# A change to a kernel

A Trainium2 kernel in raw Bass. Each change is traced through the code before it is run; then its result is given, and at the end why.

## The inputs

From the reference program:

~~~python
D_MODEL = 1024
BATCH = 1
SEQ = 256
DEPTH = 1
HEAD_DIM = 64
BLK = 128
NEG_INF = -1e30
SWA_WINDOW = 128
A_Q_HEADS = 4
A_KV_HEADS = 2
A_GROUP = A_Q_HEADS // A_KV_HEADS
A_COLS = (A_Q_HEADS + 2 * A_KV_HEADS) * HEAD_DIM
DILATED_PAIRS = ((128, 1), (512, 4), (2048, 16))
B_N_GROUPS = len(DILATED_PAIRS)
B_HEADS_PER_GROUP = 4
B_HEADS = B_N_GROUPS * B_HEADS_PER_GROUP
B_COLS = 3 * B_HEADS * HEAD_DIM
SEQ_ALIGN = BLK * max(d for _, d in DILATED_PAIRS)
C_HEADS = 8
C_NOPE = 64
C_ROPE = 32
C_V = 64
Q_LORA = 256
KV_LORA = 128
ROPE_THETA = 10000.0
C_COLS = Q_LORA + KV_LORA + C_ROPE
N_IN = A_COLS + B_COLS + C_COLS
D_MIX = A_Q_HEADS * HEAD_DIM + B_HEADS_PER_GROUP * HEAD_DIM + C_HEADS * C_V
N_BUCKETS = 32
MAX_DISTANCE = 2048
N_BIAS_HEADS = A_Q_HEADS + B_HEADS
N_GROUPS = 4
EXPERTS_PER_GROUP = 8
N_EXPERTS = N_GROUPS * EXPERTS_PER_GROUP
TOP_K = 2
D_EXPERT = 256
ROW_BLK = 256
DEEPNORM_ALPHA = (2 * DEPTH) ** 0.25
DEEPNORM_BETA = (8 * DEPTH) ** -0.25
def setup_inputs(seed=0):
    out = dict(first_inputs(seed))
    for name, value in second_inputs(seed + 1).items():
        if name != "x":
            out[name + "_2"] = value
    return out
def setup_inputs(seed=0):
    import zlib
    import numpy as np
    out = dict(_drawn_inputs(seed))
    spreads = {}
    factors = {'sinks': 7.357,
     'rel_bias': 2.99,
     'mla_q_norm': 4.641,
     'b_route_group': 4.45,
     'gqa_q_norm_2': 8.0,
     'gqa_k_norm_2': 8.0,
     'mem_norm_2': 8.0,
     'diff_lambda_2': 2.882,
     'diff_subln_2': 8.0,
     'b_route_expert': 2.982}
    for name, (base, spread) in spreads.items():
        noise = np.random.default_rng([zlib.crc32(name.encode()), seed]).standard_normal(out[name].shape)
        drawn = base * np.exp(spread * noise) if base else spread * noise
        out[name] = __import__('jax').numpy.asarray(drawn.astype(out[name].dtype))
    for name, factor in factors.items():
        out[name] = (out[name] * factor).astype(out[name].dtype)
    return out
~~~

## The kernel

This version passes the check below. Parts that the changes do not touch are left out, as marked.

~~~python
import math
from contextlib import ExitStack
import numpy as np
import concourse.bass as bass
from concourse import mybir
F32 = mybir.dt.float32
BF16 = mybir.dt.bfloat16
F32R = mybir.dt.float32r
I32 = mybir.dt.int32
ALU = mybir.AluOpType
ACT = mybir.ActivationFunctionType
X = mybir.AxisListType.X
P = 128
T = 256
D = 1024
KC = D // P
COLS = 256
SLOT = KC * COLS
RING = 12
# ... lines 20 to 22 left out
A_HEADS, B_HEADS, B_GROUPS, C_HEADS = 4, 4, 3, 8
# ... lines 24 to 27 left out
A_COLS, B_COLS = 512, 2304
# ... lines 29 to 32 left out
EXPERTS = GROUPS * PER_GROUP
# ... lines 34 to 36 left out
AT_ONCE = 4
PLACES = P // AT_ONCE
BUNCHES = EXPERTS // AT_ONCE
ROUNDS = T // PLACES
ABSENT = -1024.0
LAYERS = 2
# ... lines 43 to 50 left out
CONST = {}
# ... lines 52 to 56 left out
def constants():
# ... lines 58 to 92 left out
    for g, dil in enumerate(DILATIONS):
        at = A_HEADS + g * B_HEADS
# ... lines 95 to 97 left out
ITEMS = (["c_q", "c_kv", "a_q", "a_kv"]
         + [f"b_{x}{g}" for g in range(B_GROUPS) for x in "qkv"]
         + [f"w_out{s}" for s in range(4)])
FIRST_EXPERT = len(ITEMS)
# ... lines 102 to 120 stand in the diff
MIXERS_RING = 5
MEM_AT = 3
PIECES = {f"bunch{b}_{k}": 2 for b in range(BUNCHES) for k in range(GATE_UP)}
def slot_of(n):
    if n < FIRST_EXPERT:
        return n % MIXERS_RING
    return EXPERT_SLOTS[n - FIRST_EXPERT] if n < FIRST2 else (n - FIRST2) % MIXERS_RING
def bunch_item(b, j):
    return FIRST_EXPERT + PER_BUNCH * b + j
def all_loaded(n):
    return 16 * sum(PIECES.get(ITEMS[m], 1) for m in range(n + 1) if slot_of(m) == slot_of(n))
TAKEN_BY_DVE = ("bias", "xt2", "y1", "logit", "logitT", "rank", "swap")
Y_ORDER = ((0, 0), (0, 1), (1, 0), (1, 1), (2, 0), (3, 0), (2, 1), (3, 1))
def schedule():
    turns = []
    jobs = [("xt", k) for k in range(4)] + [("bias",), ("cnat", 0), ("cnat", 1), ("vec",)]
    jobs += [("tile1", n) for n in range(4)]
    jobs += [("ct",), ("tile1", 4), ("ckt",), ("avn",), ("cq", 0, 0), ("cq", 0, 1), ("cq", 1, 0), ("cq", 1, 1)]
    jobs += [("tile1", 5)] + [("ck", k) for k in range(4)] + [("cv", 0), ("cv", 1)]
    jobs += [("tile1", 10)] + [("cqt", k) for k in range(4)] + [("tile1", 11)]
# ... lines 141 to 143 left out
        fill += [("tile1", 4 + 2 * g), ("tile1", 5 + 2 * g), ("tile1", 10 + 2 * g), ("tile1", 11 + 2 * g),
                 ("bv", g, 0), ("bv", g, 1)]
    steps = [("A", 0, h) for h in range(A_HEADS)] + [("C", 0, h) for h in range(C_HEADS)]
    for n, s in enumerate(steps):
        turns.append((fill[n:n + 1], s))
    for h in range(B_HEADS):
        turns.append((fill[12 + h:13 + h], ("B", 0, h)))
    turns += [([], None), ([], None)]
    jobs = [("y1", s, tt) for s, tt in Y_ORDER]
    jobs += [("x1t", k) for k in range(4)] + [("logit",), ("logitT",), ("rank",)]
# ... lines 154 to 161 stand in the diff
                jobs.append(("swap", l, n - 1))
        turns.append((jobs, None))
        steps = ([("D", l, h) for h in range(D_HEADS)] + [("G", l, h) for h in range(G_HEADS)]
                 + [("M", l, h) for h in range(M_HEADS)])
        tiles = [[6, 7], [8, 15], [16, 12], [13], [14], [17, 9], [18], [20], [19], [10], [22], [21], [23], [11], [], []]
        before, behind = ([[] for _ in range(len(steps) + 2)] for _ in range(2))
        before[0].append(("swap", l, 5))
        for n, own in enumerate(tiles):
            for t in own:
                if 12 <= t <= 15:
                    behind[n + 1].append(("hsq", l, t))
                    before[n + 2].append(("swap", l, t))
                if t in V_TILES:
# ... lines 175 to 180 stand in the diff
        turns.append(([("y2", l, s, tt) for s, tt in Y_ORDER], None))
    return turns
TURNS = schedule()
JOBS = [job for jobs, _ in TURNS for job in jobs]
JOB = {job: n for n, job in enumerate(JOBS)}
# ... lines 186 to 188 left out
STEPS = [s for _, s in TURNS if isinstance(s, tuple)]
STEP = {s: n for n, s in enumerate(STEPS)}
S_JOBS = {"A": 1, "B": 3, "C": 1, "D": 2, "G": 1, "M": 1}
T_JOBS = {"A": 1, "B": 3, "C": 1, "D": 1, "G": 1, "M": 1}
# ... lines 193 to 197 left out
    return STEPS[step] in (("A", 0, 0), ("D", 0, 0), ("D", 1, 0))
def outputs_together():
    groups = []
    for n, (kind, l, h) in enumerate(STEPS):
        if kind != "B" and h % 2:
            groups[-1].append(n)
        else:
            groups.append([n])
    return groups
OUTS = outputs_together()
OUT_OF = {n: g for g, steps in enumerate(OUTS) for n in steps}
LAST_OUT_1 = OUT_OF[STEP[("B", 0, B_HEADS - 1)]] + 1
# ... lines 210 to 215 stand in the diff
    if kind == "cnat":
        return ["c_q", "c_kv"]
    if kind == "tile1":
        n = job[1]
        return ["a_q"] if n < 2 else ["a_kv"] if n < 4 else [f"b_q{(n - 4) // 2}"] if n < 10 else [f"b_k{(n - 10) // 2}"]
    if kind == "bv":
# ... lines 222 to 226 left out
    if kind == "tile2":
# ... lines 228 to 236 left out
A_Q_TILES = (("tile1", 0), ("tile1", 1))
OF_TILES, OF_ITEMS = ("tile1", "tile2"), ("bv", "y1", "y2")
# ... lines 239 to 251 left out
    before = [UNIT_OWNER[u - UNITS] for u, owner in enumerate(UNIT_OWNER) if owner == split and u >= UNITS]
# ... lines 253 to 256 left out
OPENING = [SPLIT[("tile1", 0)]] + [SPLIT[("tile2", l, 0)] for l in range(LAYERS)]
# ... lines 258 to 280 left out
def build(nc, ins, out):
    ctx = ExitStack()
    with ctx:
# ... lines 284 to 295 left out
        xT = sb("xT", [P, KC * T])
        mixT = sb("mixT", [P, KC * T])
        const = sb("const", [P, N_CONST])
        x_nat = sb("x_nat", [P, 2 * D])
        tiles = sb("tiles", [P, TILES2 * T])
        v_nat = sb("v_nat", [P, 2048])
        q_c = sb("q_c", [P, C_HEADS * T])
        k_c = sb("k_c", [P, C_HEADS * T])
# ... lines 304 to 317 left out
        def bank(n):
            return psum[:, n, :]
# ... lines 320 to 322 left out
        ident, swap, headsum, before = c_("ident"), c_("swap"), c_("headsum"), c_("before")
        slots = ring[:, :].rearrange("p (s k n) -> p s k n", s=RING, k=KC)
        x2 = x_nat[:, :].rearrange("p (t d) -> p t d", t=2)
# ... lines 326 to 362 left out
        mem_nat = tiles[:, 2048:4096].rearrange("p (t d) -> p t d", t=2)
        mem4 = tiles[:, 2048:4096].rearrange("p (t k q) -> p t k q", t=2, k=KC)
        memT = [bias[:, 2048 * l:2048 * l + 2048].rearrange("p (k t) -> p k t", k=KC) for l in range(LAYERS)]
        mem_k = v_c[:, :].rearrange("p (l n t) -> p l n t", l=LAYERS, n=2)
        mem_v = v_nat[:, 1024:2048].rearrange("p (l t n) -> p l t n", l=LAYERS, t=2)
        places4 = tiles[:, 0:256].rearrange("p (t e s) -> p t e s", t=2, e=AT_ONCE)
        places2 = tiles[:, 0:256].rearrange("p (t s) -> p t s", t=2)
        weighed4 = tiles[:, 256:512].rearrange("p (t e s) -> p t e s", t=2, e=AT_ONCE)
        weighed2 = tiles[:, 256:512].rearrange("p (t s) -> p t s", t=2)
        backs = [tiles[:, 512:768], tiles[:, 1536:1792]]
        gate_e = tiles[:, 768:1024]
        hidden = tiles[:, 1024:1280]
        hiddenT = tiles[:, 1280:1536].rearrange("p (k s) -> p k s", k=2)
        y_e = v_nat[:, 0:1024]
# ... lines 377 to 383 stand in the diff
        xn2 = probs[:, 0:2048].rearrange("p (t d) -> p t d", t=2)
        x4 = x_nat[:, :].rearrange("p (t k q) -> p t k q", t=2, k=KC)
        used = [0]
# ... lines 387 to 437 left out
        loaded = [sem(f"loaded{s}") for s in range(EXPERT_RING)]
# ... lines 439 to 441 left out
        table_in, bias_out, bias_in, mem_in = sem("table_in"), sem("bias_out"), sem("bias_in"), sem("mem_in")
        bias_b_in = sem("bias_b_in")
        p_ready = sem("p_ready")
        p_act, p_dve = sem("p_act"), sem("p_dve")
# ... lines 446 to 449 left out
        normed, turned, turned_out = sem("normed"), sem("turned"), sem("turned_out")
# ... lines 451 to 453 left out
        ln_var, ln_rstd, ln_done = sem("ln_var"), sem("ln_rstd"), sem("ln_done")
        route_dif, route_exp, route_m, route_x = sem("route_dif"), sem("route_exp"), sem("route_m"), sem("route_x")
        chosen_done, routed = sem("chosen_done"), sem("routed")
        placed, gathered_ready, gathered_out = sem("placed"), sem("gathered_ready"), sem("gathered_out")
        back_ready, back_out = sem("back_ready"), sem("back_out")
        gu_half = sem("gu_half")
        gu_ready, gate_exped, hidden_done = sem("gu_ready"), sem("gate_exped"), sem("hidden_done")
# ... lines 461 to 479 left out
            order = [j[2] for j in JOBS if j[0] == "tile2" and j[1] == l and j[2] in GATE_TILES]
# ... lines 481 to 486 left out
        def _(sp):
            def source(name):
# ... lines 489 to 499 left out
                if name[:2] == "b_":
                    at = A_COLS + 768 * "qkv".index(name[2]) + 256 * int(name[3])
# ... lines 502 to 505 left out
                if name[:4] == "mem_":
                    at = 256 * "kv".index(name[4])
# ... lines 508 to 513 left out
            def load(n):
                name, s = ITEMS[n], slot_of(n)
                src = source(name)
                sp.dma_start(slots[:, s, :, 0:src.shape[2]], src).then_inc(loaded[s], 16)
            def used_up(n):
                if n in LAST_SPLIT:
                    sp.wait_ge(lows, LAST_SPLIT[n] + 1)
                else:
                    sp.wait_ge(p_ready, LAST_JOB[ITEMS[n]] + 1)
# ... lines 523 to 529 left out
            def free_for_experts(n):
                k = slot_of(n)
                earlier = [m for m in range(FIRST_EXPERT, n) if slot_of(m) == k]
                if earlier:
                    sp.wait_ge(*expert_done(earlier[-1]))
                elif k < MIXERS_RING:
                    used_up(max(m for m in range(FIRST_EXPERT) if slot_of(m) == k))
                elif k < RING - 1:
                    owners = {UNIT_OWNER[u] for u in range(units_before(OPENING[1])) if u % UNITS // 2 == (k - 5) % 3}
                    sp.wait_ge(p_ready, max(max(users(n)) for n in owners) + 1)
                elif k == K_C:
                    sp.wait_ge(scores, s_first(STEP[("C", 0, C_HEADS - 1)]) + 1)
                elif k == TILES_MID:
                    sp.wait_ge(scores, s_first(STEP[("B", 0, B_HEADS - 1)]) + 3)
                elif k in (BIAS_LOW, BIAS_HIGH):
# ... lines 545 to 550 stand in the diff
                    sp.wait_ge(p_ready, JOB[("y1", 3, 1)] + 1)
            def load_expert(n):
                free_for_experts(n)
                b, j = divmod(n - FIRST_EXPERT, PER_BUNCH)
                e = b * AT_ONCE + j % AT_ONCE
                to = expert_slot(n)
                if j < GATE_UP:
                    half = j // AT_ONCE
                    for m, name in enumerate(("w_expert_gate", "w_expert_up")):
                        w = ins[name][0, e].rearrange("(p k) n -> p k n", p=P)
                        sp.dma_start(to[:, SLOT // 2 * m:SLOT // 2 * m + SLOT // 2].rearrange("p (k n) -> p k n", n=DE),
                                     w[:, 4 * half:4 * half + 4, :]).then_inc(loaded[slot_of(n)], 16)
                else:
                    sp.dma_start(to, ins["w_expert_down"][0, e].rearrange("(p k) n -> p (k n)", p=P)
                                 ).then_inc(loaded[slot_of(n)], 16)
            sp.dma_start(ident, ins["const_table"][:, 0:P]).then_inc(const_in, 16)
            sp.dma_start(x2, ins["x"][0].rearrange("(t p) d -> p t d", p=P)).then_inc(x_in, 16)
            for n in range(FIRST_EXPERT):
# ... lines 569 to 571 left out
                if n == 2:
                    sp.dma_start(const[:, P:N_CONST], ins["const_table"][:, P:N_CONST]).then_inc(const_rest_in, 16)
                    sp.wait_ge(p_dve, taken(JOB[("bias",)]))
                    sp.dma_start(bias_dram, bias_sb).then_inc(bias_out, 16)
                if n == 3:
                    sp.dma_start(w_uq, ins["w_uq"][0].rearrange("(k p) n -> p k n", p=P)).then_inc(latent_in, 16)
                    sp.dma_start(w_ukv, ins["w_ukv"][0]).then_inc(latent_in, 16)
                if n == 4:
                    sp.wait_ge(bias_out, 16)
                    sp.dma_start(bias3[:, 0:A_HEADS, :], shifted_rows(0, A_HEADS)).then_inc(bias_in, 16)
            for n in range(FIRST_EXPERT, FIRST2):
                load_expert(n)
            sp.wait_ge(routed, 1)
            some = sp.value_load(flags[0:1, 112:113], min_val=0, max_val=1)
            with sp.If(some):
                with sp.Fori(0, ROUNDS - 1) as r:
                    with sp.Fori(0, BUNCHES) as g:
                        flag = sp.value_load(flags[0:1, bass.ds(r * BUNCHES + g, 1)], min_val=0, max_val=1)
                        with sp.If(flag):
                            n = sp.value_load(flags[0:1, bass.ds(r * BUNCHES + g + 56, 1)], min_val=0, max_val=55)
                            sp.wait_ge(y_ready, n * 2 + 2 * BUNCHES)
                            for e in range(AT_ONCE):
                                if e:
                                    sp.wait_ge(more_used, n * 6 + e)
# ... lines 596 to 598 left out
                            for e in range(AT_ONCE):
                                if e:
                                    sp.wait_ge(more_used, n * 6 + 3 + e)
                                sp.dma_start(more_d, ins["w_expert_down"][0, bass.ds(g * AT_ONCE + e, 1)].rearrange(
                                    "o (p k) n -> p (o k n)", p=P)).then_inc(more_down_in, 16)
            for n in range(FIRST2, len(ITEMS)):
                if n < FIRST2 + MIXERS_RING:
                    sp.wait_ge(*last_expert_use(slot_of(n)))
# ... lines 607 to 610 left out
            for tt in range(2):
                sp.wait_ge(x_done, 2 * LAYERS - 1 + tt)
                sp.dma_start(out2[:, tt, :], x2[:, tt, :]).then_inc(stored, 16)
            sp.wait_ge(stored, 32)
        @block.gpsimd
        def _(pool):
            def small_loads():
                def vec(at, n, src):
                    pool.dma_start(vec_rows[at:at + n, 0:src.shape[1]], src).then_inc(vec_in, 16)
# ... lines 620 to 623 left out
                for at, name in ((35, "diff_subln_2"), (37, "gqa_q_norm_2"), (39, "gqa_k_norm_2")):
                    for j in range(2):
                        pool.dma_start(vec_rows[at:at + 2, HD * j:HD * j + HD], ins[name]).then_inc(vec_in, 16)
                pool.dma_start(sink, ins["sinks"][0].partition_broadcast(P)).then_inc(small_in, 16)
                pool.dma_start(route_b[0:GROUPS, :], ins["b_route_group"].rearrange("o g -> g o")).then_inc(small_in, 16)
                pool.dma_start(route_b[GROUPS:GROUPS + EXPERTS, :],
                               ins["b_route_expert"].rearrange("o g e -> (g e) o")).then_inc(small_in, 16)
# ... lines 631 to 633 left out
            pool.dma_start(router[:, :, 0:GROUPS],
                           ins["w_route_group"][0].rearrange("(k p) n -> p k n", p=P)).then_inc(router_in, 16)
            for g in range(GROUPS):
                pool.dma_start(router[:, :, GROUPS + PER_GROUP * g:GROUPS + PER_GROUP * (g + 1)],
                               ins["w_route_expert"][0, g].rearrange("(k p) n -> p k n", p=P)).then_inc(router_in, 16)
            pool.wait_ge(bias_out, 16)
            pool.wait_ge(p_ready, JOB[("cv", 1)] + 1)
            pool.dma_start(bias3[:, A_HEADS:BIAS_HEADS, :], shifted_rows(A_HEADS, BIAS_HEADS - A_HEADS)
# ... lines 642 to 652 stand in the diff
                               ).then_inc(post_in, 16)
        @block.tensor
        def _(pe):
            def arrived(name):
                pe.wait_ge(loaded[slot_of(ITEM[name])], all_loaded(ITEM[name]))
            def product(dst, left, right, first, last):
# ... lines 659 to 680 left out
            def output_product(dst, job, phase):
                order = [k for a, b in MIX_PARTS[phase] for k in range(a, b)]
                waits = {a: mix_part(phase, n) for n, (a, b) in enumerate(MIX_PARTS[phase])}
                return natural_product(dst, job, mix_low3, order, waits if job[-2:] == (0, 0) else {})
            def from_act(job):
                pe.wait_ge(p_act, taken(JOB[job]))
# ... lines 687 to 699 left out
            def run(job, j):
# ... lines 701 to 727 left out
                elif kind == "tile1":
                    mm = turned_product(dst, job, 0)
                elif kind == "avn":
                    from_act(("tile1", 3))
# ... lines 732 to 776 left out
                elif kind == "mk":
                    l, n = job[1:]
                    pe.wait_ge(memT_out, KC // 2)
# ... lines 780 to 786 left out
                elif kind == "x1t":
                    pe.wait_ge(ln_done, 2)
# ... lines 789 to 815 left out
                elif kind == "tile2":
# ... lines 817 to 819 left out
                    from_act(("tile2", l, n))
# ... lines 821 to 824 left out
                    from_act(("tile2", l, n))
# ... lines 826 to 849 left out
                        from_act(("tile1", tile))
# ... lines 851 to 867 left out
                        from_act(("tile1", 10 + 2 * g + 1))
# ... lines 869 to 900 left out
                        from_act(("tile2", l, 20 + h // 2))
# ... lines 902 to 914 left out
            def run_turn(step):
# ... lines 916 to 918 left out
                for m in range(T_JOBS[kind]):
# ... lines 920 to 923 left out
                    if kind in "AC":
                        at = [0, P, 2 * P]
                    elif kind == "B":
                        at = [P * m, 3 * P + T * m, 3 * P + T * m + P]
                    else:
                        at = [0, T, P, T + P]
                    for c, a in enumerate(at):
                        mm = pe.transpose(dst[:, P * c:P * c + P], pr[:, a:a + P], ident)
                    mm.then_inc(turned, 1)
            def run_out(group):
                steps = OUTS[group]
                kind, l, h = STEPS[steps[0]]
                apart = kind == "B" and h > 0
                if group > apart:
                    pe.wait_ge(o_out, group - apart)
                if kind == "B":
                    from_act(("bv", B_GROUPS - 1, 1))
                elif kind == "A":
                    from_act(("avn",))
                elif kind == "C":
                    from_act(("cv", 1))
                elif kind == "D":
                    from_act(("vn", l, 6 + h // 2))
                elif kind == "G":
                    from_act(("vn", l, 16))
                def values(h, m):
                    if kind == "A":
                        return [va[:, tt, HD * (h // 2):HD * (h // 2) + HD] for tt in range(2)]
                    if kind == "B":
                        return [vb[:, tt, m, HD * h:HD * h + HD] for tt in range(2)]
                    if kind == "C":
                        return [vc3[:, tt, HD * h:HD * h + HD] for tt in range(2)]
                    if kind == "D":
                        return [v2[:, tt, h // 2, HD * (h % 2):HD * (h % 2) + HD] for tt in range(2)]
                    if kind == "G":
                        return [v2[:, tt, 3, HD * (h // 3):HD * (h // 3) + HD] for tt in range(2)]
                    return [mem_v[:, l, tt, HD * h:HD * h + HD] for tt in range(2)]
                for m in range(T_JOBS[kind]):
                    last = m == T_JOBS[kind] - 1
                    pe.wait_ge(turned_out, t_first(steps[-1]) + m + 1)
                    for tt in range(2):
                        for step in steps:
                            h = STEPS[step][2]
                            n = t_first(step) + m
                            o = bank(5)[HD * (h % 2):HD * (h % 2) + HD, 0:T]
                            pt = probsT[:, 512 * (n % 4):512 * (n % 4) + 512]
                            v = values(h, m)[tt]
                            if tt == 0:
                                mm = pe.matmul(o, v, pt[:, 0:T], start=(m == 0), stop=False)
                            elif kind in "ABC":
                                mm = pe.matmul(o[:, P:T], v, pt[:, T:T + P], start=False, stop=last)
# ... lines 975 to 993 stand in the diff
                                      hidden.rearrange("p (q k) -> p k q", k=2)[:, k, :], ident)
                mm.then_inc(hT_ready, 1)
            def add_back(back):
                for tt in range(2):
                    for half in range(2):
                        mm = pe.matmul(bank(2 * tt + half), back[:, P * tt:P * tt + P],
# ... lines 1000 to 1020 stand in the diff
                    pe.wait_ge(loaded[slot_of(n)], all_loaded(n))
                for half in range(2):
                    for k in range(2):
                        for e, n in enumerate(items):
                            a = D * k + 512 * half
                            mm = pe.matmul(bank((7, 5)[half])[PLACES * e:PLACES * e + PLACES, :],
# ... lines 1027 to 1032 left out
            def more_bunch(n):
# ... lines 1034 to 1036 left out
                pe.wait_ge(gathered_out, 2 * i + 2)
                for e in range(AT_ONCE):
                    pe.wait_ge(more_in, n * (32 * AT_ONCE) + 32 * (e + 1))
# ... lines 1040 to 1046 left out
                mm.then_inc(gu_ready, 1)
# ... lines 1048 to 1051 left out
                for e in range(AT_ONCE):
                    pe.wait_ge(more_down_in, n * (16 * AT_ONCE) + 16 * (e + 1))
# ... lines 1054 to 1061 left out
                    if e < AT_ONCE - 1:
                        mm.then_inc(more_used, 1)
                pe.wait_ge(y0_out, i + 1)
                pe.wait_ge(y1_out, i + 1)
                add_back(backs[0])
            def experts():
# ... lines 1068 to 1076 stand in the diff
                                      x2[:, m // 2, 512 * (m % 2):512 * (m % 2) + 512],
                                      start=True, stop=False, skip_group_check=True)
                    if b + 1 < BUNCHES:
# ... lines 1080 to 1089 left out
                    pe.wait_ge(back_out, min(b + 2, BUNCHES))
                    pe.wait_ge(gathered_out, 2 * min(b + 2, BUNCHES))
# ... lines 1092 to 1097 left out
                pe.wait_ge(memT_out, KC // 2)
                with pe.If(some):
                    with pe.Fori(0, ROUNDS - 1) as r:
                        with pe.Fori(0, BUNCHES) as g:
                            flag = pe.value_load(flags[0:1, bass.ds(r * BUNCHES + g, 1)], min_val=0, max_val=1)
                            with pe.If(flag):
                                n = pe.value_load(flags[0:1, bass.ds(r * BUNCHES + g + 56, 1)], min_val=0, max_val=55)
                                more_bunch(n)
                for b in range(4):
                    mm = pe.matmul(bank(b), zeros_b[:, 0:P], zeros_b[:, :], start=False, stop=True, skip_group_check=True)
# ... lines 1108 to 1123 stand in the diff
                    if not opens(step):
                        run_turn(step - 1)
                elif jobs == []:
# ... lines 1127 to 1134 left out
        def _(act):
# ... lines 1136 to 1141 left out
            act.dma_start(bucket_sb[:, 0:VALS], ins["const_bucket"]).then_inc(table_in, 16)
            act.dma_start(rel_sb, ins["rel_bias"]).then_inc(table_in, 16)
            act.dma_start(unseen_sb, ins["const_unseen"]).then_inc(table_in, 16)
            def take(job, j):
# ... lines 1146 to 1156 left out
                elif kind == "tile1":
# ... lines 1158 to 1193 left out
                elif kind == "tile2":
                    l, n = job[1:]
                    if 12 <= n <= 15:
                        act.activation(sq_tile(n), src[:, 0:T], ACT.Square).then_inc(squared, 1)
                        at = (37 if n < 15 else 39) + l
# ... lines 1199 to 1218 left out
            def gate_sigmoid(l, n):
                e = exp_tile(n)
                act.wait_ge(p_act, taken(JOB[("tile2", l, n)]))
                link(act.activation(e, e, ACT.Ln, bias=1.0))
                act.activation(e, e, ACT.Exp, scale=-1.0).then_inc(sigmoid, 1)
            def exps(step):
# ... lines 1225 to 1229 left out
                if step >= 2:
                    act.wait_ge(turned, t_first(step - 1))
# ... lines 1232 to 1260 left out
            def outs(group):
                h = STEPS[OUTS[group][0]][2]
                act.wait_ge(o_out, group)
                act.wait_ge(o_ready, group + 1)
                act.activation(mix3[:, h // 2, :], bank(5)[:, 0:T], ACT.Copy
                               ).then_inc(o_out, 1)
            def take_turned(step):
                kind = STEPS[step][0]
                w = 3 * P if kind in "ABC" else 4 * P
                for m in range(T_JOBS[kind]):
# ... lines 1271 to 1274 left out
                    act.wait_ge(turned, n + 1)
# ... lines 1276 to 1280 left out
            def layer_stats(n, tt):
                act.wait_ge(ln_var, 2 * n + tt + 1)
                inverse_root(ln_rs[:, tt:tt + 1], mv3[:, tt, 1:2], bias=eps5).then_inc(ln_rstd, 1)
            def start_layer(l, tt):
                if l == 0:
                    act.wait_ge(ln_done, 2 + tt + 1)
# ... lines 1287 to 1292 left out
            def high(n):
                item = item_split(n)
                act.wait_ge(loaded[slot_of(item)], all_loaded(item))
# ... lines 1296 to 1298 left out
            def x_high(phase, part):
                if phase == 0:
                    act.wait_ge(p_act, taken(JOB[("xt", 3)]))
                else:
                    act.wait_ge(p_dve, taken(JOB[("xt2", phase - 1, part // 2, part % 2)]))
# ... lines 1304 to 1319 left out
            def memory_turned(k):
                act.wait_ge(mem_turned, k + 1)
                for l in range(LAYERS):
                    for c in range(2):
                        at = 16 + 8 * l + 2 * k + c
# ... lines 1325 to 1327 left out
            def gathered_part(i, half, to):
                act.wait_ge(gathered_ready, 2 * i + half + 1)
                act.activation(to[:, 4 * half:4 * half + 4, :], bank(4 + half).rearrange("p (k s) -> p k s", k=4), ACT.Copy
                               ).then_inc(gathered_out, 1)
            def gate_exp(i):
                act.wait_ge(gu_ready, i + 1)
# ... lines 1334 to 1347 left out
            def experts():
# ... lines 1349 to 1365 left out
                with act.If(some):
                    with act.Fori(0, ROUNDS - 1) as r:
                        with act.Fori(0, BUNCHES) as g:
                            flag = act.value_load(flags[0:1, bass.ds(r * BUNCHES + g, 1)], min_val=0, max_val=1)
                            with act.If(flag):
                                n = act.value_load(flags[0:1, bass.ds(r * BUNCHES + g + 56, 1)], min_val=0, max_val=55)
                                more_bunch(n + BUNCHES)
# ... lines 1373 to 1388 stand in the diff
                for job in jobs:
# ... lines 1390 to 1399 stand in the diff
                    if job == ("tile1", 0):
                        act.wait_ge(c_sums, 1)
                        inverse_root(c_rs, c_sq).then_inc(c_rstd, 1)
                    if not BY_DVE[j]:
# ... lines 1404 to 1407 left out
                        if job[0] == "y2" and job[2] == 3:
                            l, tt = job[1], job[3]
                            act.wait_ge(y_sum, 2 * l + tt + 1)
                            inverse_root(y_rs[:, tt:tt + 1], y_ms[:, tt:tt + 1], 1.0 / D, eps6).then_inc(y_rstd, 1)
                        if job == ("y2", 0, 2, 1):
                            start_layer(1, 0)
                        if job == ("tile2", 0, 3):
                            act.wait_ge(lam_sum, 1)
                            act.activation(lam_e, lam_s, ACT.Exp).then_inc(lam_exp, 1)
                    elif job[:2] == ("y1", 3):
                        layer_stats(0, job[2])
                    elif job[0] == "logitT":
                        act.wait_ge(route_dif, 1)
                        act.activation(g_exp, g_dif, ACT.Exp).then_inc(route_exp, 1)
                        act.wait_ge(route_m, 1)
# ... lines 1423 to 1429 stand in the diff
                    if not opens(step):
                        take_turned(step - 1)
# ... lines 1432 to 1434 left out
                    if what[0] in "DG" and STEP[what] - STEP[("D", what[1], 0)] in (4, 6, 8):
                        n = (STEP[what] - STEP[("D", what[1], 0)]) // 2 - 2
                        act.wait_ge(o_out, OUT_OF[STEP[("D", what[1], 2 * n)]] + 1)
# ... lines 1438 to 1451 left out
        def _(dve):
# ... lines 1453 to 1521 left out
            def take(job, j):
# ... lines 1523 to 1550 left out
                elif kind == "swap":
# ... lines 1552 to 1556 left out
                    else:
                        dve.wait_ge(p_act, taken(JOB[("tile2", l, n)]))
# ... lines 1559 to 1574 left out
            def maxes(step):
# ... lines 1576 to 1580 left out
                if kind in "AB" and step >= 2:
                    dve.wait_ge(turned, t_first(step - 1))
# ... lines 1583 to 1649 left out
            def outs(group):
                kind, l, h = STEPS[OUTS[group][0]]
                chunk = {"A": 0, "B": 2, "C": 4, "D": 0, "G": 3, "M": 6}[kind] + h // 2
                dve.wait_ge(o_ready, group + 1)
                rows = slice(HD * (h % 2), HD * (h % 2) + HD) if kind == "B" else ALL
                src = bank(5)[rows, 0:T]
                if kind in "GM":
                    n = GATE_TILES[chunk]
                    if (kind, h) == ("G", 0):
                        dve.wait_ge(o_out, group)
                    dve.wait_ge(gate_silu, silu_nth(l, n))
                    dve.tensor_tensor(mix3[rows, chunk, :], src, tile3[rows, n, :], ALU.mult).then_inc(o_out, 1)
                else:
                    dve.tensor_copy(mix3[rows, chunk, :], src).then_inc(o_out, 1)
# ... lines 1664 to 1675 left out
            def scaled(n, tt):
                dve.wait_ge(ln_rstd, 2 * n + tt + 1)
                xs = x2[:, tt, :]
                dve.scalar_tensor_tensor(xs, xs, ln_rs[:, tt:tt + 1], ln_row[:, 1, :], ALU.mult, ALU.add
                                         ).then_inc(ln_done, 1)
# ... lines 1681 to 1745 left out
            def places(g, r, then):
# ... lines 1747 to 1749 left out
                else:
                    rk, gt = (a[:, :, bass.ds(g * AT_ONCE, AT_ONCE)] for a in (rank3, gates3))
                    at = CONST["places"][0] + PLACES
# ... lines 1753 to 1774 left out
            def more_bunch(n, g, r):
                i = n + BUNCHES
                at = [0]
                def mlink(ins_):
                    at[0] += 1
                    ins_.then_inc(moe_chain, 1)
                    dve.wait_ge(moe_chain, n * LINKS + at[0])
# ... lines 1782 to 1786 left out
            def experts():
# ... lines 1788 to 1791 left out
                for b in range(BUNCHES):
# ... lines 1793 to 1798 left out
                    if b == MEM_AT - 1:
                        dve.wait_ge(mem_in, 16)
                        link(rms(mem_sq[:, 0:1], mem_nat[:, 0, :], D, mem_junk, 1e-6))
                        rms(mem_sq[:, 1:2], mem_nat[:, 1, :], D, mem_junk, 1e-6).then_inc(mem_sum, 1)
# ... lines 1803 to 1861 left out
            def end_layer(l, tt):
                dve.wait_ge(p_act, taken(JOB[("y2", l, 3, tt)]))
                dve.tensor_reduce(y_ms[:, tt:tt + 1], y_sq[:, 4 * tt:4 * tt + 4], X, ALU.add).then_inc(y_sum, 1)
                link(gained(l, 3, tt))
                dve.wait_ge(y_rstd, 2 * l + tt + 1)
                dve.scalar_tensor_tensor(x2[:, tt, :], y_nat[:, tt, :], y_rs[:, tt:tt + 1], x2[:, tt, :],
# ... lines 1868 to 1873 stand in the diff
                    if step == 0:
                        dve.wait_ge(bias_in, 16)
                    if what == ("B", 0, 0):
                        dve.wait_ge(bias_b_in, 16)
# ... lines 1878 to 1885 stand in the diff
                        silu(*due)
                    subs_due, gates_due, lows_now, lows_due = [], [], lows_due, []
                    if not jobs or jobs[0][0] != "swap":
# ... lines 1889 to 1896 left out
                for job in jobs:
# ... lines 1898 to 1907 left out
                    if job == ("tile1", 0):
                        latent_sums()
                    if job == ("tile1", 2):
# ... lines 1911 to 1927 left out
                    if job[0] == "tile2" and job[2] in GATE_TILES:
                        gates_due.append(job[1:])
                    if job == ("tile2", 0, 3):
# ... lines 1931 to 1943 left out
                        end_layer(job[1], job[3])
                    j += 1
# ... lines 1946 to 1951 stand in the diff
                    if drained == 0:
                        norms(step)
                        if OUT_OF[step - 1] != OUT_OF[step]:
                            outs(OUT_OF[step - 1])
                    else:
                        outs(OUT_OF[step])
                    if STEPS[step][0] == "M":
                        mix_low_part(STEPS[step][1] + 1, drained)
# ... lines 1960 to 1982 left out
~~~

## The check

Each version is built for the chip and then run in the instruction-level simulator with its race detector on. The run must end, and the outputs must be finite and agree with the reference within bounds. A version can fail by a data race, a semaphore race, a deadlock, NaN or inf, wrong values, a read of memory that it has not written, or a refusal by the build. The simulator fills memory that was never written with NaN and refuses most reads of bytes that still belong to an earlier tile.

## Change 1, to the kernel above

~~~diff
--- before.py
+++ after.py
@@ -102,19 +102,25 @@
 ITEMS += [f"bunch{b}_{k}" for b in range(BUNCHES) for k in range(3 * AT_ONCE)]
 LOAD_ORDER2 = [0, 1, 2, 3, 4, 7, 8, 6, 9, 10, 5, 11]
 for _l in range(LAYERS):
-    ITEMS += [f"mem_k{_l}", f"mem_v{_l}"] + [f"in{_l}_{n}" for n in LOAD_ORDER2] + [f"out{_l}_{s}" for s in range(4)]
+    _in = [f"in{_l}_{n}" for n in LOAD_ORDER2]
+    ITEMS += ([f"mem_k{_l}", f"mem_v{_l}"] + _in if _l == 0 else [f"mem_k{_l}"] + _in + [f"mem_v{_l}"])
+    ITEMS += [f"out{_l}_{s}" for s in range(4)]
 ITEM = {name: n for n, name in enumerate(ITEMS)}
-BIAS_LOW, BIAS_HIGH, PROBS_T, MIX_T, X_T, K_C, TILES_MID = range(RING, RING + 7)
-FIRST_SLOTS = (K_C, TILES_MID, BIAS_HIGH, BIAS_LOW, PROBS_T, 2, 3, 4, 0, 1, 6, 9, 7, 10, 5, 8, 11, MIX_T, X_T)
-ONCE = (TILES_MID, BIAS_HIGH, BIAS_LOW)
+BIAS_LOW, BIAS_HIGH, PROBS_T, MIX_T, X_T, K_C, TILES_MID, LN_ROWS = range(RING, RING + 8)
+FIRST_SLOTS = (K_C, TILES_MID, BIAS_HIGH, BIAS_LOW, PROBS_T, 2, 3, 4, 0, 1, 6, 9, 7, 10, 5, 8, 11, MIX_T, LN_ROWS, X_T)
+ONCE = (TILES_MID, BIAS_HIGH, BIAS_LOW, LN_ROWS)
+NEXT_LAYERS = (0, 1, 2, 3)
 EXPERT_RING = len(FIRST_SLOTS)
 PER_BUNCH = 12
 def expert_slots():
-    at = list(FIRST_SLOTS)
+    at, free = [], list(FIRST_SLOTS)
     for i in range(PER_BUNCH * BUNCHES):
-        if at[i] not in ONCE:
-            at.append(at[i])
-    return at[:PER_BUNCH * BUNCHES]
+        last = i >= PER_BUNCH * (BUNCHES - 1)
+        at.append(next(k for k in free if not (last and k in NEXT_LAYERS)))
+        free.remove(at[-1])
+        if at[-1] not in ONCE:
+            free.append(at[-1])
+    return at
 EXPERT_SLOTS = expert_slots()
 GATE_UP = 8
 FIRST2 = FIRST_EXPERT + PER_BUNCH * BUNCHES
@@ -154,8 +160,11 @@
     turns.append((jobs, None))
     turns.append(([], "experts"))
     for l in range(LAYERS):
-        jobs = [("mk", l, 0), ("mk", l, 1), ("xt2", l, 0, 0), ("xt2", l, 0, 1), ("mv", l, 0),
-                ("xt2", l, 1, 0), ("xt2", l, 1, 1), ("mv", l, 1)]
+        turned = [[("xt2", l, tt, half) for half in range(2)] for tt in range(2)]
+        if l == 0:
+            jobs = [("mk", l, 0), ("mk", l, 1), ("mv", l, 0)] + turned[0] + turned[1] + [("mv", l, 1)]
+        else:
+            jobs = turned[0] + [("mk", l, 0)] + turned[1] + [("mk", l, 1)]
         for n in range(6):
             jobs.append(("tile2", l, n))
             if n >= 1:
@@ -175,6 +184,9 @@
                     behind[n + 1].append(("vn", l, t))
         for n in range(3):
             behind[6 + 2 * n].append(("hso", l, n))
+        if l:
+            for tt in range(2):
+                behind[14 + tt].append(("mv", l, tt))
         for n, s in enumerate(steps):
             turns.append((before[n] + [("tile2", l, t) for t in tiles[n]] + behind[n], s))
         turns += [([], None), ([], None)]
@@ -210,6 +222,7 @@
 def due_out(step):
     last = step - 2
     return OUT_OF[last] if not opens(step) and not opens(step - 1) and OUTS[OUT_OF[last]][-1] == last else None
+LONG = ("tile1", "bv", "tile2", "mv")
 S_OWNER = [n for n, s in enumerate(STEPS) for _ in range(S_JOBS[s[0]])]
 def item_of(job):
     kind = job[0]
@@ -377,7 +390,8 @@
         gathered2 = [q_c[:, 1024 * m:1024 * m + 1024].rearrange("p (k s) -> p k s", k=KC) for m in range(2)]
         more_g, more_u, more_d = (ring[:, SLOT * k:SLOT * k + SLOT] for k in (9, 10, 11))
         beyond_ring = {BIAS_LOW: bias[:, 0:2048], BIAS_HIGH: bias[:, 2048:4096], PROBS_T: probsT[:, :],
-                       MIX_T: mixT[:, :], X_T: xT[:, :], K_C: k_c[:, :], TILES_MID: tiles[:, 2048:4096]}
+                       MIX_T: mixT[:, :], X_T: xT[:, :], K_C: k_c[:, :], TILES_MID: tiles[:, 2048:4096],
+                       LN_ROWS: tiles[:, 4096:6144]}
         def expert_slot(n):
             k = slot_of(n)
             return ring[:, SLOT * k:SLOT * k + SLOT] if k < RING else beyond_ring[k]
@@ -545,6 +559,8 @@
                     sp.wait_ge(maxed, STEP[("B", 0, B_HEADS - 1)] + 1)
                 elif k == PROBS_T:
                     sp.wait_ge(o_ready, LAST_OUT_1)
+                elif k == LN_ROWS:
+                    sp.wait_ge(ln_done, 2)
                 elif k == X_T:
                     sp.wait_ge(p_ready, JOB[("logit",)] + 1)
                 else:
@@ -642,11 +658,11 @@
                            ).then_inc(bias_b_in, 16)
             for n, name in enumerate(("ln1_g", "ln1_b")):
                 pool.dma_start(ln_row[:, n, :], ins[name][0].partition_broadcast(P)).then_inc(ln1_in, 16)
-            pool.wait_ge(ln_done, 2)
+            pool.wait_ge(gu_half, 1)
+            pool.dma_start(mem_nat, ins["mem_2"][0].rearrange("(t p) d -> p t d", p=P)).then_inc(mem_in, 16)
+            pool.wait_ge(gu_ready, 1 + FIRST_SLOTS.index(LN_ROWS) // PER_BUNCH)
             for n, name in enumerate(("ln2_g", "ln2_b")):
                 pool.dma_start(ln_row[:, n, :], ins[name][0].partition_broadcast(P)).then_inc(ln2_in, 16)
-            pool.wait_ge(gu_half, 1)
-            pool.dma_start(mem_nat, ins["mem_2"][0].rearrange("(t p) d -> p t d", p=P)).then_inc(mem_in, 16)
             pool.wait_ge(p_ready, JOB[("mv", 0, 1)] + 1)
             for n in range(LAYERS):
                 pool.dma_start(post_row[:, n, :], ins["post_norm_2"][n].partition_broadcast(P)
@@ -975,19 +991,23 @@
                             else:
                                 mm = pe.matmul(o, v, pt[:, T:2 * T], start=False, stop=last)
                 mm.then_inc(o_ready, 1)
-            def gather():
-                for half in range(2):
-                    dst = bank(4 + half)
-                    for c in range(4):
-                        k = 4 * half + c
-                        for tt in range(2):
-                            mm = pe.matmul(dst[:, P * c:P * c + P],
-                                           x2[:, tt, :].rearrange("p (q k) -> p k q", k=KC)[:, k, :],
-                                           places2[:, tt, :], start=(tt == 0), stop=(tt == 1))
-                    mm.then_inc(gathered_ready, 1)
+            def gather_half(half):
+                dst = bank(4 + half)
+                for c in range(4):
+                    k = 4 * half + c
+                    for tt in range(2):
+                        mm = pe.matmul(dst[:, P * c:P * c + P],
+                                       x2[:, tt, :].rearrange("p (q k) -> p k q", k=KC)[:, k, :],
+                                       places2[:, tt, :], start=(tt == 0), stop=(tt == 1))
+                mm.then_inc(gathered_ready, 1)
+            def turn_weighed():
                 for tt in range(2):
                     mm = pe.transpose(bank(7)[:, P * tt:P * tt + P], weighed2[:, tt, :], ident)
                 mm.then_inc(back_ready, 1)
+            def gather():
+                for half in range(2):
+                    gather_half(half)
+                turn_weighed()
             def turn_hidden(dst):
                 for k in range(2):
                     mm = pe.transpose(dst[:, P * k:P * k + P],
@@ -1000,21 +1020,18 @@
                                        y_e[:, 512 * half:512 * half + 512], start=False, stop=False,
                                        skip_group_check=True)
                 mm.then_inc(summed, 1)
-            def gate_up(b):
-                for half in range(2):
-                    pe.wait_ge(gathered_out, 2 * b + half + 1)
-                    items = [bunch_item(b, AT_ONCE * half + e) for e in range(AT_ONCE)]
-                    for n in items:
-                        pe.wait_ge(loaded[slot_of(n)], all_loaded(n))
-                    for k in range(4 * half, 4 * half + 4):
-                        for e, n in enumerate(items):
-                            w = expert_slot(n).rearrange("p (m k n) -> p m k n", m=2, k=4)[:, :, k % 4, :]
-                            mm = pe.matmul(bank(6)[PLACES * e:PLACES * e + PLACES, :],
-                                           gathered2[b % 2][:, k, PLACES * e:PLACES * e + PLACES], w,
-                                           start=(k == 0), stop=(k == KC - 1))
-                    if half == 0:
-                        mm.then_inc(gu_half, 1)
-                mm.then_inc(gu_ready, 1)
+            def gate_up(b, half):
+                pe.wait_ge(gathered_out, 2 * b + half + 1)
+                items = [bunch_item(b, AT_ONCE * half + e) for e in range(AT_ONCE)]
+                for n in items:
+                    pe.wait_ge(loaded[slot_of(n)], all_loaded(n))
+                for k in range(4 * half, 4 * half + 4):
+                    for e, n in enumerate(items):
+                        w = expert_slot(n).rearrange("p (m k n) -> p m k n", m=2, k=4)[:, :, k % 4, :]
+                        mm = pe.matmul(bank(6)[PLACES * e:PLACES * e + PLACES, :],
+                                       gathered2[b % 2][:, k, PLACES * e:PLACES * e + PLACES], w,
+                                       start=(k == 0), stop=(k == KC - 1))
+                mm.then_inc((gu_half, gu_ready)[half], 1)
             def down(b):
                 items = [bunch_item(b, GATE_UP + e) for e in range(AT_ONCE)]
                 for n in items:
@@ -1068,9 +1085,13 @@
                 pe.wait_ge(p_dve, taken(JOB[("rank",)]))
                 pe.wait_ge(setup, 2)
                 pe.wait_ge(placed, 1)
-                gather()
+                gather_half(0)
                 for b in range(BUNCHES):
-                    gate_up(b)
+                    gate_up(b, 0)
+                    if b == 0:
+                        gather_half(1)
+                        turn_weighed()
+                    gate_up(b, 1)
                     if b == 0:
                         for m in range(4):
                             pe.matmul(bank(m), diagonal[:, P * (m // 2):P * (m // 2) + P],
@@ -1108,16 +1129,22 @@
                     if b % 2 == 1:
                         mm.then_inc(moe_done, 1)
             j = step = drained = 0
+            out_due = None
             for jobs, what in TURNS:
                 if what in STEP:
                     step = STEP[what]
                     run_scores(step)
-                    if due_out(step) is not None:
-                        run_out(due_out(step))
+                    out_due = due_out(step)
                     drained = 0
                 for job in jobs:
                     run(job, j)
                     j += 1
+                    if out_due is not None and job[0] in LONG:
+                        run_out(out_due)
+                        out_due = None
+                if out_due is not None:
+                    run_out(out_due)
+                    out_due = None
                 if what == "experts":
                     experts()
                 elif what is not None:
@@ -1373,16 +1400,15 @@
                 act.wait_ge(y_ready, 2 * BUNCHES)
                 for n in AT_EXPERTS:
                     high(n)
-                for tt in range(2):
-                    layer_stats(1, tt)
+                layer_stats(1, 0)
             j = step = drained = 0
             gates_due = []
+            out_due = None
             for jobs, what in TURNS:
                 if what in STEP:
                     step = STEP[what]
-                    if due_out(step) is not None and STEPS[step - 2][0] == "D":
-                        outs(due_out(step))
                     exps(step)
+                    out_due = due_out(step) if STEPS[step - 2][0] == "D" else None
                     if what == ("B", 0, 2):
                         mix_high(0, 0)
                     drained = 0
@@ -1390,10 +1416,12 @@
                     for n in SPLIT_AT.get(j, ()):
                         high(n)
                     if job == ("mk", 0, 1):
+                        layer_stats(1, 1)
+                    if job == ("mv", 0, 0):
                         start_layer(0, 0)
                     if job == ("xt2", 0, 0, 0):
                         start_layer(0, 1)
-                    if job == ("mk", 1, 1):
+                    if job == ("mk", 1, 0):
                         start_layer(1, 1)
                     if job[0] == "xt2":
                         x_high(job[1] + 1, 2 * job[2] + job[3])
@@ -1423,7 +1451,13 @@
                         act.activation(e_x, e_t, ACT.Exp).then_inc(route_x, 1)
                     if job[0] == "tile2" and job[2] in GATE_TILES:
                         gates_due.append(job[1:])
+                    if out_due is not None and job[0] in LONG:
+                        outs(out_due)
+                        out_due = None
                     j += 1
+                if out_due is not None:
+                    outs(out_due)
+                    out_due = None
                 if what == "experts":
                     experts()
                 elif what is not None:
@@ -1868,6 +1902,7 @@
                                          ALU.mult, ALU.add).then_inc(x_done, 1)
             j = step = drained = 0
             subs_due, gates_due, lows_due, lows_now = [], [], [], []
+            out_due = None
             for jobs, what in TURNS:
                 if what in STEP:
                     step = STEP[what]
@@ -1878,8 +1913,7 @@
                     if not opens(step):
                         norms(step - 1)
                     maxes(step)
-                    if due_out(step) is not None and STEPS[step - 2][0] != "D":
-                        outs(due_out(step))
+                    out_due = due_out(step) if STEPS[step - 2][0] != "D" else None
                     for due in subs_due:
                         sub_norm(*due)
                     for due in gates_due:
@@ -1946,6 +1980,12 @@
                     for n in lows_now:
                         low(n)
                     lows_now = []
+                    if out_due is not None and job[0] in LONG:
+                        outs(out_due)
+                        out_due = None
+                if out_due is not None:
+                    outs(out_due)
+                    out_due = None
                 if what == "experts":
                     experts()
                 elif what is None and jobs == []:
~~~

### Trace

1. Hunks in order.
 - ITEMS: for layer 1, `mem_v1` moves behind the twelve `in1_*` loads.
 - Slots: new `LN_ROWS` in `FIRST_SLOTS` and `ONCE`; `expert_slots` keeps the last bunch out of slots 0 to 3.
 - `schedule`: new order of mk, mv and xt2; `mv 1 tt` goes to `behind[14 + tt]`.
 - `LONG` added; `beyond_ring` gets `tiles[:, 4096:6144]`; SP waits `ln_done` 2 for it.
 - Pool: `mem_nat` load first, the `ln2` rows after `gu_ready`.
 - PE: `gather` and `gate_up` split in halves (banks 4, 5, 6, 7); `experts` interleaves them.
 - PE, ACT and DVE main loops: `run_out`/`outs` deferred to after the first LONG job of a turn (bank 5, `o_ready`, `o_out`).
 - ACT: `layer_stats(1, 1)` and `start_layer` tied to other jobs.

2. Slots. The first 20 items take `FIRST_SLOTS` in order. `LN_ROWS` is index 18, so item 18: bunch 1, j = 6, a gate/up item. After the four ONCE slots drop out, 16 circulate. At i = 84 (8 bunches, 96 items) slots 0 to 3 are passed over; 12 others remain for 12 items. `all_loaded` counts through `slot_of`, so the waits follow the new map. The slot ends at column 6144 = 24 tiles of 256, inside a buffer that must hold tile 23. This closes.

3. Can `ln2` overwrite expert 18? Pool waits `gu_ready, 1 + 18 // 12` = 2. `gu_ready` is raised at the end of `gate_up(b, 1)`, so 2 means bunch 1's gate/up has read every one of its slots. PE matmuls complete in program order, as the Trainium skill's TensorE page states. In the other direction, SP waits `ln_done` 2 before item 18, after both `scaled(0, tt)` have read `ln_row[:, 1, :]`. `mem_nat` shares TILES_MID (item 1, j = 1), read in bunch 0's first half, and Pool waits `gu_half` 1. Closed.

4. Does the split gather hang or spoil a sum? PE: `gather_half(0)` raises `gathered_ready` to 1; `gate_up(0, 0)` waits `gathered_out` 1, which `gathered_part(0, 0)` gives; then half 1 gives 2, and `gate_up(0, 1)` waits `gathered_out` 2. The open group is in bank 6, while the intervening starts are in banks 4, 5 and 7, so the PSUM rule about clearing bits per bank is not met. The ACT lines that order its takes in `experts` are left out; each printed wait has an earlier producer.

5. ACT statistics. `layer_stats(1, 1)` now precedes the take of `mk 0 1`. PE's `mk` waits `memT_out`, and no split of the memory product is named in `OF_ITEMS` or `OF_TILES`. DVE's place for the second `scaled(1, 1)` and its norm triggers are left out (1803 to 1861, 1911 to 1927), so nothing is settled there. `start_layer(1, 1)` at `mk 1 0` still stands before `xt2 1 1 0`.

6. Loads of layer 1. Order: `mem_k1`, 12 `in`, `mem_v1`, 4 `out`. With five ring slots, `mem_v1` and `out0..3` occupy five different slots; `mem_v1` waits only for an earlier `in` item whose tiles come at or before turn 13. No cycle is visible.

7. Deferred `run_out`, early and middle steps. In a turn with a tile2 job, PE runs scores, the first tile2, then `run_out`; ACT takes that job, and ACT or DVE runs `outs` at that place. The positions agree and each `outs` waits `o_ready`. Turns without a LONG job fall through to the trailing `if out_due is not None`. Closed for order between the queues.

8. Moved writer of `mem_v`. The 16 steps of layer 1 are D 0 to 5, G 6 to 11, M 12 to 15: the 16-entry `tiles` list, three D value chunks of two heads, gate chunks from 3 to 5 for G and from 6 for M agree. `behind[14 + tt].append(("mv", l, tt))` puts `mv 1 0` in turn 14 and `mv 1 1` in turn 15. The first M group is local steps 12 and 13; `last = step - 2` makes it due at local step 15, the same turn.

9. PE in turn 15: `run_scores`, `out_due` = group (12, 13), then the jobs. `tiles[15]` is empty, so the LONG job is `mv 1 1`. PE runs its product, which raises `p_ready`, and then directly `run_out(out_due)`. Question: what makes PE wait until the product has been copied from PSUM into `mem_v[:, 1, 1]`?

10. Waits in `run_out` for kind M. `pe.wait_ge(o_out, group - apart)`: satisfied by the outs of G's last pair, due in turn 13. The chain of `from_act` covers B, A, C, D and G and has no M branch. `pe.wait_ge(turned_out, t_first(steps[-1]) + m + 1)`: this is step 13's transposition copy, which ACT does in `take_turned(step - 1)` at the end of turn 14, before any take in turn 15. Then `values` returns `mem_v[:, l, tt, HD * h:HD * h + HD]`; with tt = 0 two matmuls run, then tt = 1 reads `mem_v[:, 1, 1, ...]`.

11. Could the wait at the head of `run(mv 1 1)` cover it? That wait stands before the product itself, so it cannot cover that product's copy. Whether ACT or DVE takes the job does not matter: either take needs the `p_ready` from the product just issued, and none of the three waits of step 10 needs that take. The matmul is on PE's queue and the copy on another engine; the Trainium skill's overview says engines run in parallel and synchronise only through semaphores. Before the change both `mv 1` jobs stood ahead of all tiles of the layer, whose later `from_act` waits cover them. Layer 0 keeps that arrangement.

12. Also `mv 1 0`: taken in turn 14. If ACT takes it, step 13's `turned_out` follows it in ACT's order; if DVE does, the head wait of a later job may or may not cover it (lines left out). `mv 1 1` needs no such detail. `memT[1]` must live longer, but it already survived all of layer 0's steps.

13. Forecast: the slot map, the `ln2` rows and the split gather hold. The fault met on every schedule is in layer 1's turn 15: the copy of `mv 1 1` into `v_nat` columns 1792 to 2047 is unordered with PE's tt = 1 reads in `run_out` of the first M pair. Those bytes belong to the same raw buffer, so the race detector should report it before stale values reach the outputs. A hang from the hidden DVE triggers is the smaller alternative.

Verdict before the run: it fails with a data race (chance of passing: 7 in 100).

### Result

The version failed with a data race.

~~~text
RaceCondition: Single-core race (core 0)
WRITE(v_nat) without proper synchronization with prior op READ(v_nat) which is PE instruction #3386, but this WRITE is only synchronized with PE instructions through #3383.
Prior Instruction I-5042 :  PE Matmult out=[dt.float32@psum_set+2560:[[4096, 64], [1, 256]]] in=[dt.float32@probsT_set+256:[[2048, 128], [1, 256]], dt.float32@v_nat_set+1792:[[2048, 128], [1, 64]]] start_tensor_calc=False stop_tensor_calc=True tile_size=(128, 64) tile_position=(0, 0) 
Current Instruction I-6608 : ACT Activation wait:S[p_ready]>=176 out=[dt.float32@v_nat_set+1792:[[2048, 128], [1, 256]]] in=[dt.float32@psum_set+3584:[[4096, 128], [1, 256]], 0, 1, 0] func=ActivationFunctionType.Copy  update:S[p_act]++1
~~~

## Trying a fix

Steps 9 to 11 found it: PE #3386 reads `v_nat` from column 1792, head 0 of `mem_v[:, 1, 1]`; ACT I-6608 copies all 256 columns there from bank 7. `run_out` needs an M branch waiting on `p_act` for `mv l 1`, whose count includes ACT's earlier takes.

~~~diff
--- before.py
+++ after.py
@@ -963,4 +963,6 @@
                 elif kind == "G":
                     from_act(("vn", l, 16))
+                elif kind == "M":
+                    from_act(("mv", l, 1))
                 def values(h, m):
                     if kind == "A":
~~~

PE now reads `mem_v` only after ACT's copy of `mv l 1`. ACT needs only the product that PE issued before `run_out`, and the M outs belong to DVE, so no printed wait closes a cycle. In layer 0 the copy came long before. What remains is a second fault that this one hid, perhaps in something that overwrites `memT[1]` or in the DVE statistics behind left-out lines; neither is visible, so passing is likely. Chance of passing: 84 in 100.

The patched version passed the check.

The run confirms that ordering PE after ACT's copy removes the race and that no second fault lay behind it in the simulator; the patched version was not run on a chip. It cures the fault and keeps all of the change. It gives up the overlap of that copy with the pair's tt = 0 matmuls, which need only `mv l 0`.

## Why change 1 failed

Engines run in parallel and are ordered only by semaphores, as the Trainium skill's overview says. A wait that orders a product on PE's own queue therefore says nothing of the copy that another engine makes of it. Before the change both `mv 1` products stood ahead of the layer's tiles, and later `from_act` waits likely covered their copies. A chip could multiply by old `v_nat` bytes; no chip run shows it.

The trace in hindsight. The forecast was right. Steps 9 to 11 decided it.

Step 4 says "the intervening starts are in banks 4, 5 and 7". Between the halves of bunch 0 only `gather_half(1)` (bank 5) and `turn_weighed` (bank 7) run; bank 4 belongs to `gather_half(0)`, before the group opens. Step 11 says "none of the three waits of step 10", but step 10 names two for kind M, `o_out` and `turned_out`.

The message settles that ACT takes `mv 1 1`. Steps 4, 5, 8 and 12 lean on left-out lines, and step 3 on the unprinted place of `ln_row`. The patched version shows no simulator hang from the hidden DVE triggers.

To carry over. When a job that fills a buffer moves next to its reader on another queue, check that some wait ahead of the read covers the copy out of PSUM, not just the product. It may stand in the reader's own branch, or be a wait for a later compute instruction of the copying engine.
